# A change to a kernel

A Trainium2 kernel in raw Bass. Each change is traced through the code before it is run; then its result is given, and at the end why.

## The inputs

From the reference program:

~~~python
D_MODEL = 1024
BATCH = 1
SEQ = 1024
DEPTH = 2
CTX_LEN = 256
GRID_W = 64
F32 = jnp.float32
GLA_HEADS = 4
GLA_DK = 64
GLA_DV = 64
GLA_GATE_RANK = 16
GLA_GATE_NORM = 16.0
GLA_CHUNK = 64
DIFF_HEADS = 4
DIFF_DH = 32
DIFF_DV = 2 * DIFF_DH
SWA_HEADS = 8
SWA_KV_HEADS = 2
SWA_Q_PER_KV = SWA_HEADS // SWA_KV_HEADS
SWA_DH = 64
WINDOW = 128
BLOCK = 128
ROPE_BASE = 10000.0
GLA_QK_W = GLA_HEADS * GLA_DK
GLA_V_W = GLA_HEADS * GLA_DV
DIFF_QK_W = DIFF_HEADS * 2 * DIFF_DH
DIFF_V_W = DIFF_HEADS * DIFF_DV
SWA_Q_W = SWA_HEADS * SWA_DH
SWA_KV_W = SWA_KV_HEADS * SWA_DH
IN_SPLITS = (GLA_QK_W, GLA_QK_W, GLA_V_W, GLA_V_W, GLA_GATE_RANK, GLA_GATE_RANK,
             DIFF_QK_W, DIFF_QK_W, DIFF_V_W, SWA_Q_W, SWA_KV_W, SWA_KV_W)
IN_WIDTH = 2 * GLA_QK_W + 2 * GLA_V_W + 2 * GLA_GATE_RANK + 2 * DIFF_QK_W + DIFF_V_W + SWA_Q_W + 2 * SWA_KV_W
MIX_WIDTH = GLA_V_W + DIFF_V_W + SWA_Q_W
FFN_HIDDEN = ((8 * D_MODEL // 3 + 255) // 256) * 256
def setup_inputs(seed: int = 0) -> dict:
    key = jax.random.key(seed)
    ks = jax.random.split(key, 20)
    D = D_MODEL
    def nrm(k, shape, s):
        return jax.random.normal(k, shape, F32) * s
    return {
        'x': nrm(ks[0], (BATCH, SEQ, D), 1.0),
        'c': nrm(ks[1], (BATCH, D), 1.0),
        'ctx': nrm(ks[2], (BATCH, CTX_LEN, D), 1.0),
        'c_ctx': nrm(ks[3], (D,), 1.0),
        'w_ada': nrm(ks[4], (DEPTH, D, 6 * D), 0.5 * D ** -0.5),
        'b_ada': nrm(ks[5], (DEPTH, 6 * D), 0.02),
        'w_in': nrm(ks[6], (DEPTH, D, IN_WIDTH), D ** -0.5),
        'w_gla_gate': nrm(ks[7], (DEPTH, 2, GLA_GATE_RANK, GLA_QK_W), GLA_GATE_RANK ** -0.5),
        'b_gla_gate': nrm(ks[8], (DEPTH, 2, GLA_QK_W), 0.1),
        'gla_norm_g': 1.0 + nrm(ks[9], (DEPTH, GLA_DV), 0.02),
        'diff_lambda': nrm(ks[10], (DEPTH, 4, DIFF_DH), 0.1),
        'diff_norm_g': 1.0 + nrm(ks[11], (DEPTH, DIFF_DV), 0.02),
        'swa_sink': nrm(ks[12], (DEPTH, SWA_HEADS), 0.5),
        'w_out': nrm(ks[13], (DEPTH, MIX_WIDTH, D), MIX_WIDTH ** -0.5 * DN_BETA),
        'ln_g': 1.0 + nrm(ks[14], (DEPTH, 2, D), 0.02),
        'ln_b': nrm(ks[15], (DEPTH, 2, D), 0.02),
        'w_ffn_gate': nrm(ks[16], (DEPTH, D, FFN_HIDDEN), D ** -0.5),
        'w_ffn_up': nrm(ks[17], (DEPTH, D, FFN_HIDDEN), D ** -0.5),
        'w_ffn_down': nrm(ks[18], (DEPTH, FFN_HIDDEN, D), FFN_HIDDEN ** -0.5 * DN_BETA),
    }
def setup_inputs(seed=0):
    import zlib
    import numpy as np
    out = dict(_drawn_inputs(seed))
    spreads = {}
    factors = {'ctx': 5.035,
     'b_ada': 4.993,
     'w_gla_gate': 7.588,
     'b_gla_gate': 8.0,
     'gla_norm_g': 51.24,
     'diff_lambda': 8.0,
     'diff_norm_g': 44.266,
     'swa_sink': 200.0}
    for name, (base, spread) in spreads.items():
        noise = np.random.default_rng([zlib.crc32(name.encode()), seed]).standard_normal(out[name].shape)
        drawn = base * np.exp(spread * noise) if base else spread * noise
        out[name] = __import__('jax').numpy.asarray(drawn.astype(out[name].dtype))
    for name, factor in factors.items():
        out[name] = (out[name] * factor).astype(out[name].dtype)
    return out
~~~

## The kernel

This version passes the check below. Parts that the changes do not touch are left out, as marked.

~~~python
import math
from contextlib import ExitStack
import concourse.bass as bass
import concourse.mybir as mybir
F32 = mybir.dt.float32
F32R = mybir.dt.float32r
I32 = mybir.dt.int32
ALU = mybir.AluOpType
ACT = mybir.ActivationFunctionType
AX = mybir.AxisListType
P = 128
LAYERS = 2
D = 1024
KT = D // P
N_CTX, N_LAT = 256, 1024
T = N_CTX + N_LAT
CTX_TILES, LAT_TILES = N_CTX // P, N_LAT // P
TILES = CTX_TILES + LAT_TILES
BANK = 512
# ... lines 20 to 36 left out
NCH = T // CH
LEVELS = [64, 32, 16, 8, 4, 2, 1]
DIFF_HEADS, DIFF_DH = 4, 32
SWA_HEADS, SWA_Q_PER_KV, SWA_DH = 8, 4, 64
SWA_KEYS = N_CTX + 3 * P
# ... lines 42 to 56 left out
        self.r, self.units, self.before = r, units, before
# ... lines 58 to 76 left out
    def sem(name):
        return nc.alloc_semaphore(phase + name)
# ... lines 79 to 85 left out
        sb, ps, sem = allocators(nc, ctx, "ada_")
# ... lines 87 to 134 left out
def norm_tiles(nc, t, res, kind, layer, tiles, last):
    with nc.cleanup_on_exit(), ExitStack() as ctx:
        sb, ps, sem = allocators(nc, ctx, f"norm_{kind}{layer}_")
# ... lines 138 to 153 left out
        gate = sb(nm + "gate", [P, 2, D]) if post else None
# ... lines 155 to 157 left out
        scale = sb(nm + "scale", [P, 2, KT])
# ... lines 159 to 229 left out
        def _(sp):
# ... lines 231 to 235 left out
            def step(i, r, live):
# ... lines 237 to 242 left out
                if has_chunk(i, r - MUL, live, MUL):
                    u = r - MUL
                    l, cols = chunk(i, u)
                    bias = t["b_ada"][l:l + 1, cols].to_broadcast([2, BANK])
                    if not isinstance(i, int) or chunk_count(i, u) > 2:
                        wait_apart(sp, row_done, chunk_count(i, u) - 2, sp_passed)
                    sp.dma_start(aB[:, u % 2, :], bias).then_inc(bias_in[u % 2], 16)
# ... lines 250 to 307 left out
        def _(dve):
            if attn:
                for k in range(KT):
                    dve.wait_ge(wo_hi, k + 1)
                    dve.tensor_tensor(wolo[:, k, :], staging[k % NS], wohi[:, k, :].bitcast(F32), ALU.subtract).then_inc(wo_lo, 1)
            dve.wait_ge(const_in, const_loads)
            if modulated:
                dve.tensor_scalar(scale[:, streams[0]:2, :], scale[:, streams[0]:2, :], 1.0, None, ALU.add).then_inc(one_plus, 1)
# ... lines 316 to 327 left out
            def step(i, r, live):
                if post and live(SUM):
# ... lines 330 to 338 left out
                    dve.tensor_tensor(h[:, s, :], y, gate[:, stream(i, u), :], ALU.mult).then_inc(gated, 1)
# ... lines 340 to 372 left out
        def _(act):
# ... lines 374 to 381 left out
            def normalize(i, u, j, dst):
                s = u % 2
                act.wait_ge(mv_done[j], count(i, u))
                act.activation(sd[:, s, j:j + 1], mv[:, s, j, 1:2], ACT.Sqrt, bias=eps[:, 0:1]).then_inc(sd_done[j], 1)
# ... lines 386 to 388 left out
                act.activation(dst[:, s, :], h[:, s, :], ACT.Identity, scale=rstd[:, s, j:j + 1], bias=nmu[:, s, j:j + 1]).then_inc(normed[j], 1)
            def step(i, r, live):
# ... lines 391 to 395 left out
                if modulated and live(SPLIT):
                    u, s = r - SPLIT, (r - SPLIT) % 2
                    act.wait_ge(turned, count(i, u))
                    for k in range(KT):
                        m = act.activation(x[:, s, k * P:(k + 1) * P], TR[:, s, k, :], ACT.Identity,
                                           scale=scale[:, stream(i, u), k:k + 1], bias=shift[:, stream(i, u), k:k + 1])
# ... lines 402 to 408 left out
        def _(pool):
            pool.memset(eps[:, :], EPS).then_inc(eps_set, 1)
            for st in streams:
                if modulated:
                    for dst, at in ((shift, next_mod[1]), (scale, next_mod[2])):
                        pool.dma_start(dst[:, st, :], t["mod"][next_mod[0], 1 - st, at * D:(at + 1) * D].rearrange("(k p) -> p k", p=P)).then_inc(const_in, 16)
                if post:
                    pool.dma_start(gate[:, st, :], t["mod"][layer, 1 - st:2 - st, gate_at * D:(gate_at + 1) * D].to_broadcast([P, D])).then_inc(const_in, 16)
# ... lines 417 to 420 left out
            def step(i, r, live):
                if attn and live(0):
                    s = r % 2
                    pool.wait_ge(mix_hi, count(i, r))
                    pool.tensor_tensor(mlo[:, s, :, :], mix[:, 0, :, :], mhi[:, s, :, :].bitcast(F32), ALU.subtract).then_inc(mix_lo, 1)
# ... lines 426 to 429 left out
                if modulated and live(SPLIT):
# ... lines 431 to 433 left out
                    pool.tensor_tensor(ulo[:, :, at], x[:, s, :].rearrange("p (k n) -> p k n", k=KT), uhi[:, :, at].bitcast(F32), ALU.subtract).then_inc(u_lo, 1)
            stagger(pool, step)
def input_projection(nc, t, res, layer):
    with nc.cleanup_on_exit(), ExitStack() as ctx:
        sb, ps, sem = allocators(nc, ctx, f"in{layer}_")
# ... lines 439 to 484 left out
        def _(pool):
# ... lines 486 to 491 left out
            def split(n, i, s, first):
                pool.wait_ge(w_hi, n + 1)
                pool.tensor_tensor(wlo[:, s, :, :], raw[:, s, :].rearrange("p (k n) -> p k n", k=KT),
                                   whi[:, s, :, :].bitcast(F32), ALU.subtract).then_inc(w_ready, 1)
# ... lines 496 to 552 left out
        def _(dve):
            dve.wait_ge(rope_in, 32)
            def rope(n, i, s, table, first=False):
                m = n - PLAIN_TILES + 1
                x = stage[:, s, N_CTX:T]
                wait_apart(dve, evacuated, (n + 1) * NCHK, passed)
                dve.stream_shuffle(swap[:, s, :], x, MASK).then_inc(swapped, 1)
                dve.wait_ge(swapped, m)
                dve.tensor_tensor(x, x, cos[:, table, :], ALU.mult).then_inc(cos_done, 1)
                dve.tensor_tensor(swap[:, s, :], swap[:, s, :], sin[:, table, :], ALU.mult).then_inc(sin_done, 1)
                dve.wait_ge(cos_done, m)
                dve.wait_ge(sin_done, m)
                dve.tensor_tensor(x, x, swap[:, s, :], ALU.add).then_inc(roped, 1)
                dve.wait_ge(roped, m)
                if not first:
                    dve.wait_ge(stored_hl[s], (i - PLAIN_TILES // 2) * 32)
                dve.tensor_copy(shi[:, s, :], stage[:, s, :]).then_inc(out_hi, 1)
                dve.wait_ge(out_hi, m)
                dve.tensor_tensor(slo[:, s, :], stage[:, s, :], shi[:, s, :].bitcast(F32), ALU.subtract).then_inc(out_lo, 1)
            for s in range(2):
                rope(PLAIN_TILES + s, PLAIN_TILES // 2, s, 0, True)
            for lo, hi, table in ((T_DQ // 2 + 1, T_SQ // 2, 0), (T_SQ // 2, pairs, 1)):
                with dve.Fori(lo, hi) as i:
                    for s in range(2):
                        rope(i * 2 + s, i, s, table)
            rope(IN_TILES - 1, pairs, 0, 1)
def gated_linear_attention(nc, t, res, layer):
    with nc.cleanup_on_exit(), ExitStack() as ctx:
        sb, ps, sem = allocators(nc, ctx, f"gla{layer}_")
        nm = f"gla{layer}_"
        ident = res["ident"]
        H, STEPS, RING = 4, 5, 3
        NS = H * STEPS
        HALF = P // 2
        PAIRS = NCH // 2
        BACK = [1, 0] + list(range(NCH - 1, 1, -1))
        zs = sb(nm + "z", [P, T])
        wg = sb(nm + "wg", [P, 4, 2, HALF])
        lv = sb(nm + "levels", [P, 2 + len(LEVELS), P], F32R)
        ghi = sb(nm + "ghi", [P, NCH, 4 * P], F32R)
        glo = sb(nm + "glo", [P, NCH, 4 * P], F32R)
        kq = sb(nm + "kq", [P, 2, 2, T])
        E = sb(nm + "E", [P, 2, 2, T])
        X = sb(nm + "X", [P, RING, T])
        XAB = sb(nm + "XAB", [P, 2, 2, T])
        A = sb(nm + "A", [P, 2, NCH, P])
        V = sb(nm + "V", [P, NCH, 2 * P])
        KT_ = sb(nm + "KeT", [P, NCH, P])
        S = sb(nm + "S", [P, 2, NCH, HALF])
        dec = sb(nm + "dec", [P, 2, NCH])
        masks = sb(nm + "masks", [P, 10, HALF], I32)
        out = sb(nm + "out", [P, 2, T])
        go = sb(nm + "go", [P, 2, T])
        zero = sb(nm + "zero", [P, BANK], F32R)
        normg = sb(nm + "normg", [P, 1])
        block_mean = sb(nm + "block_mean", [P, P])
        eps = sb(nm + "eps", [P, 1])
        sd = sb(nm + "sd", [P, 2, 2 * NCH])
        rs = sb(nm + "rs", [P, 2, 2 * NCH])
        U = ps(nm + "unit", [P, 2, 3 * BANK])
        DP = ps(nm + "dist", [P, 2, BANK])
        load = {n: sem(f"gla_{n}_in") for n in ("z", "w", "lv", "v", "mask", "go", "g", "bm")}
        kq_in = [sem(f"kq_in{s}") for s in range(2)]
        tables, tables_set = 2 + len(LEVELS), sem("tables_set")
# ... lines 617 to 622 stand in the diff
        silu_done, gate_ready, squared, rs_done, og_done, stored = (
# ... lines 624 to 631 stand in the diff
            order.append(name)
            taker.append((engine, takes))
        for g in range(NS):
            h, p = divmod(g, STEPS)
            if p == 0:
                if h:
                    plan(("output", h - 1), "act", 1)
                plan(("keys", h), "act", 2)
                plan(("diagonal", h), "dve", 1)
            elif p == 1:
                plan(("level", h, 0), "act", 2)
                plan(("states", h), "dve", NCH - 1)
                plan(("level", h, 1), "act", 4)
            else:
                for l in range(2 * p - 2, min(2 * p, len(LEVELS))):
                    plan(("level", h, l), "dve", 2)
                if h == 2 and p == 3:
                    plan(("mean", 0), "act", 1)
                if h == 2 and p == 4:
                    plan(("root", 0), "dve", 1)
        for name, engine in ((("output", H - 1), "act"), (("mean", 1), "act"), (("root", 1), "dve")):
            plan(name, engine, 1)
        at = {name: n for n, name in enumerate(order)}
        def taken(name):
            engine = taker[at[name]][0]
            return sum(k for e, k in taker[:at[name] + 1] if e == engine)
        def left(name):
            return sum({"keys": 1, "level": 1, "diagonal": 1, "output": 4}.get(x[0], 0) for x in order[:at[name]])
        def made(name):
            return at[name] + 1
        pieces = [[range(4 * k, min(4 * k + 4, NCH)) for k in range(3)] if g % STEPS == 4 else [range(2 * k, 2 * k + 2) for k in range(PAIRS)]
                  for g in range(NS)]
        first_piece = [sum(len(x) for x in pieces[:g]) for g in range(NS + 1)]
        def levels_of(g):
            h, p = divmod(g, STEPS)
            return [] if p == 0 else list(range(2 * p - 2, min(2 * p, len(LEVELS))))
        def x_before(g):
            return sum(len(levels_of(j)) or 1 for j in range(g))
        def x_count(h, l):
            return x_before(h * STEPS + 1 + l // 2) + l % 2 + 1
        def ab_count(h):
            return x_before(h * STEPS) + 1
        def level_number(h, l):
            return h * len(LEVELS) + l
        def fslot(s, c):
            return U[:, s, c * HALF:(c + 1) * HALF]
        def bslot(s, c):
            return U[:, s, 3 * BANK - T // 2 + c * HALF:3 * BANK - T // 2 + (c + 1) * HALF]
        def chunk(c):
            return slice(c * P, (c + 1) * P)
        def halves(ap, m):
            return ap.rearrange("p (n h m) -> p n h m", h=2, m=m)
        UP, DOWN = slice(0, HALF), slice(HALF, P)
        @block.sync
        def _(sp):
            for base in (0, 64):
                sp.dma_start(zs[base:base + GATE_RANK, :], proj[T_Z * P:T_Z * P + GATE_RANK, 0:T]).then_inc(load["z"], 16)
                rows = slice(T_Z * P + GATE_RANK, T_Z * P + 2 * GATE_RANK)
                sp.dma_start(zs[base + GATE_RANK:base + 2 * GATE_RANK, 1:T], proj[rows, 0:T - 1]).then_inc(load["z"], 16)
                sp.dma_start(zs[base + GATE_RANK:base + 2 * GATE_RANK, 0:1], proj[rows, T - 1:T]).then_inc(load["z"], 16)
            sp.wait_ge(wg_zero, 1)
            for base in (0, 64):
                for d in range(2):
                    sp.dma_start(wg[base + d * GATE_RANK:base + (d + 1) * GATE_RANK, :, d, :],
                                 t["w_gate"][layer, d].rearrange("r (h k) -> r h k", h=H)).then_inc(load["w"], 16)
                    sp.dma_start(wg[base + 32:base + 33, :, d, :], t["b_gate"][layer, d:d + 1, :].rearrange("a (h k) -> a h k", h=H)).then_inc(load["w"], 16)
            sp.dma_start(out[:, :, :], proj[T_GV * P:(T_GV + 2) * P, 0:T].rearrange("(i p) n -> p i n", p=P)).then_inc(load["v"], 16)
            sp.dma_start(X[:, 2, 0:tables * P].rearrange("p (l n) -> p l n", n=P), t["gla_levels"]).then_inc(load["lv"], 16)
            def keys_and_queries(h):
                for rows, a, b in ((UP, T_GK, T_GQ), (DOWN, T_GQ, T_GK)):
                    for which, tile in ((0, a), (1, b)):
                        sp.dma_start(kq[rows, h % 2, which, :], proj[tile * P + h * HALF:tile * P + (h + 1) * HALF, 0:T]).then_inc(kq_in[h % 2], 16)
            keys_and_queries(0)
            keys_and_queries(1)
            sp.dma_start(go[:, :, :], proj[T_GO * P:(T_GO + 2) * P, 0:T].rearrange("(i p) n -> p i n", p=P)).then_inc(load["go"], 16)
            sp.dma_start(masks[:, :, :], t["gla_masks"]).then_inc(load["mask"], 16)
            sp.dma_start(block_mean[:, :], t["block_mean"]).then_inc(load["bm"], 16)
            for half in range(2):
                sp.dma_start(normg[half * 64:(half + 1) * 64, :], t["gla_norm_g"][layer].rearrange("(p a) -> p a", a=1)).then_inc(load["g"], 16)
            for h in range(2, H):
                sp.wait_ge(unit_done, made(("diagonal", h - 2)))
                sp.wait_ge(x_dve, x_count(h - 2, len(LEVELS) - 1))
                sp.wait_ge(x_pool, x_count(h - 2, len(LEVELS) - 1))
                keys_and_queries(h)
            for i in range(2):
                sp.wait_ge(dve_took, taken(("root", i)))
                sp.dma_start(t["mix"][i * P:(i + 1) * P, :], out[:, i, :]).then_inc(stored, 16)
            sp.wait_ge(stored, 32)
        @block.gpsimd
        def _(pool):
            pool.memset(wg[:, :, :, :], 0.0).then_inc(wg_zero, 1)
            pool.wait_ge(wg_zero, 1)
            for n, base in enumerate((0, 64)):
                pool.memset(zs[base + 32:base + 33, :], 1.0).then_inc(ones_set, 1)
                pool.wait_ge(ones_set, n + 1)
            pool.memset(S[:, :, :, :], 0.0).then_inc(zeroed, 1)
            pool.memset(dec[:, :, :], 0.0).then_inc(zeroed, 1)
            pool.memset(eps[:, :], EPS).then_inc(eps_set, 1)
# ... lines 730 to 736 stand in the diff
                if h >= 2:
                    pool.wait_ge(dve_took, taken(("states", h - 2)))
                if h:
                    pool.wait_ge(x_pool, x_before(h * STEPS))
                pool.tensor_copy(dec[UP, h % 2, 1:9], ends[UP, 1:9]).then_inc(dec_done, 1)
                pool.wait_ge(dec_done, 3 * h + 1)
                pool.tensor_copy(dec[DOWN, h % 2, 1:2], ends[DOWN, 0:1]).then_inc(dec_done, 1)
                pool.wait_ge(dec_done, 3 * h + 2)
                pool.tensor_copy(dec[DOWN, h % 2, 2:9], ends[DOWN, 9:2:-1]).then_inc(dec_done, 1)
                pool.wait_ge(dec_done, 3 * h + 3)
            for g in range(NS):
                h, p = divmod(g, STEPS)
                pool.wait_ge(e_done, first_piece[g + 1])
                if p == 0:
                    pool.wait_ge(kq_in[h % 2], 64 * (h // 2 + 1))
                    if h >= 2:
                        pool.wait_ge(unit_done, made(("output", h - 2)))
                    decays(h)
                    pool.tensor_tensor(XAB[:, h % 2, 1, :], E[:, g % 2, 1, :], kq[:, h % 2, 0, :], ALU.mult).then_inc(x_pool, 1)
                for l in levels_of(g):
                    m, v = LEVELS[l], level_number(h, l)
                    if v >= RING:
                        pool.wait_ge(unit_done, made(("level",) + divmod(v - RING, len(LEVELS))))
                    pool.tensor_tensor(halves(X[:, v % RING, :], m)[:, :, 0, :], halves(E[:, g % 2, l % 2, :], m)[:, :, 0, :],
                                       halves(kq[:, h % 2, 0, :], m)[:, :, 0, :], ALU.mult).then_inc(x_pool, 1)
        @block.tensor
        def _(pe):
            pe.wait_ge(load["z"], 96)
            pe.wait_ge(load["w"], 128)
# ... lines 766 to 772 stand in the diff
                                   wg[rows, :, :, :].rearrange("p h d k -> p (h d k)"), start=True, stop=True)
                mm.then_inc(logits, 1)
            pe.wait_ge(load["v"], 16)
            n = 0
            for i in range(2):
                for c0 in range(0, NCH, 4):
                    if n >= 2:
                        pe.wait_ge(v_copied, n - 1)
                    for c in range(c0, min(c0 + 4, NCH)):
                        mm = pe.transpose(DP[:, n % 2, (c - c0) * P:(c - c0 + 1) * P], out[:, i, chunk(c)], ident[:, :])
                    mm.then_inc(v_turned, 1)
                    n += 1
            pe.wait_ge(v_copied, 6)
            pe.wait_ge(tables_set, 2)
            def distances(g, k):
                if g >= NS or k >= len(pieces[g]):
                    return
                h, p = divmod(g, STEPS)
                w = P if p == 4 else 2 * P
                q = first_piece[g] + k
                if q >= 2:
                    pe.wait_ge(e_done, q - 1)
                for a, c in enumerate(pieces[g][k]):
                    if g == 0:
                        pe.wait_ge(glo_done, c // 2 + 1)
                    piece = DP[:, q % 2, a * w:(a + 1) * w]
                    table = lv[:, :, :].rearrange("p l n -> p (l n)")[:, 2 * p * P:2 * p * P + w]
                    pe.matmul(piece, ghi[:, c, chunk(h)], table, start=True, stop=False)
                    mm = pe.matmul(piece, glo[:, c, chunk(h)], table, start=False, stop=True)
                mm.then_inc(d_done, 1)
            def slot(name):
                n = at[name]
                if n >= 2:
                    pe.wait_ge(act_took if taker[n - 2][0] == "act" else dve_took, taken(order[n - 2]))
                return n % 2
            def keys(h):
                s = slot(("keys", h))
                pe.wait_ge(x_dve, ab_count(h))
                pe.wait_ge(x_pool, ab_count(h))
                for c in range(NCH):
                    if c == 8:
                        pe.wait_ge(bank_left, left(("keys", h)) + 1)
                    pe.transpose(fslot(s, c), XAB[UP, h % 2, 1, chunk(c)], ident[UP, UP])
                    mm = pe.transpose(bslot(s, c), XAB[DOWN, h % 2, 0, chunk(c)], ident[DOWN, DOWN])
                    if c == 1:
                        mm.then_inc(bank_left, 1)
                mm.then_inc(unit_done, 1)
            def diagonal(h):
                s = slot(("diagonal", h))
                for c in range(PAIRS):
                    if c == 4:
                        pe.wait_ge(bank_left, left(("diagonal", h)) + 1)
                    for rows, c_ in ((UP, c), (DOWN, c + PAIRS)):
                        mm = pe.matmul(U[:, s, chunk(c_)], kq[rows, h % 2, 0, chunk(c_)], kq[rows, h % 2, 1, chunk(c_)], start=True, stop=True)
                    if c == 2:
                        mm.then_inc(bank_left, 1)
                mm.then_inc(unit_done, 1)
            def states(h):
                s = slot(("states", h))
                pe.wait_ge(act_took, taken(("keys", h)))
                for j in range(NCH - 1):
                    for rows, c in ((UP, j), (DOWN, BACK[j])):
                        mm = pe.matmul(U[rows, s, j * HALF:(j + 1) * HALF], KT_[:, c, rows], V[:, c, h * HALF:(h + 1) * HALF], start=True, stop=True)
                mm.then_inc(unit_done, 1)
            def level(h, l):
# ... lines 838 to 841 left out
                for c in range(NCH):
                    x = X[:, v % RING, chunk(c)]
# ... lines 844 to 850 left out
            def output(h):
# ... lines 852 to 855 left out
                for t0, tn in ((0, BANK), (BANK, BANK), (2 * BANK, T - 2 * BANK)):
                    pe.matmul(U[:, s, t0:t0 + tn], zero[:, 0:P], zero[:, 0:tn], start=True, stop=False, skip_group_check=True)
                fence = left(("output", h))
                for k in range(NCH):
                    f, b = k, (k + PAIRS) % NCH
                    if f in (4, 8):
                        pe.wait_ge(bank_left, fence + (1 if f == 4 else 3))
                    if f > 0:
                        mm = pe.matmul(U[rows, s, chunk(f)], S[UP, h % 2, f, :], XAB[UP, h % 2, 0, chunk(f)],
# ... lines 865 to 868 left out
                        pe.wait_ge(bank_left, fence + (2 if b == 0 else 4))
                    if b != 1:
                        mm = pe.matmul(U[rows, s, chunk(b)], S[DOWN, h % 2, BACK.index(b), :], XAB[DOWN, h % 2, 1, chunk(b)],
                                       start=False, stop=False, skip_group_check=True)
                        if b in (7, 9):
                            mm.then_inc(bank_left, 1)
                for c in range(NCH):
                    mm = pe.matmul(U[rows, s, chunk(c)], V[:, c, h * HALF:(h + 1) * HALF], A[:, h % 2, c, :], start=False, stop=True, skip_group_check=True)
                mm.then_inc(unit_done, 1)
            def mean(i):
                s = slot(("mean", i))
                pe.wait_ge(squared, i + 1)
                for c in range(NCH):
                    mm = pe.matmul(U[:, s, 2 * c:2 * c + 2], square[:, chunk(c)], block_mean[:, 0:P:HALF], start=True, stop=True)
                mm.then_inc(unit_done, 1)
            def root(i):
                s = slot(("root", i))
                pe.wait_ge(rs_done, i + 1)
                for c in range(NCH):
                    for half, rows in enumerate((UP, DOWN)):
                        spread = rs[:, i, 2 * c + half:2 * c + half + 1].to_broadcast([P, HALF])
                        mm = pe.matmul(U[rows, s, chunk(c)], spread, ident[:, :], start=True, stop=True)
                mm.then_inc(unit_done, 1)
            for g in range(2):
                for k in range(len(pieces[g])):
                    distances(g, k)
            pe.wait_ge(load["bm"], 16)
            for g in range(NS):
                h, p = divmod(g, STEPS)
                distances(g + 2, 0)
                distances(g + 2, 1)
                if p == 0:
                    if h:
                        output(h - 1)
                    distances(g + 2, 2)
                    keys(h)
                    distances(g + 2, 3)
                    diagonal(h)
                elif p == 1:
                    level(h, 0)
                    distances(g + 2, 2)
                    states(h)
                    distances(g + 2, 3)
                    level(h, 1)
                else:
                    level(h, 2 * p - 2)
                    distances(g + 2, 2)
                    distances(g + 2, 3)
                    if p < 4:
                        level(h, 2 * p - 1)
                    if h == 2 and p == 3:
                        mean(0)
                    if h == 2 and p == 4:
                        root(0)
                distances(g + 2, 4)
            output(H - 1)
            mean(1)
            root(1)
        @block.scalar
# ... lines 928 to 941 stand in the diff
                q = first_piece[g] + k
                act.wait_ge(d_done, q + 1)
                if k == 0 and g >= 2:
                    act.wait_ge(x_dve, x_before(g - 1))
                    act.wait_ge(x_pool, x_before(g - 1))
                    if (g - 2) % STEPS == 0:
                        act.wait_ge(dec_done, 3 * ((g - 2) // STEPS + 1))
                c0, n = pieces[g][k][0], len(pieces[g][k])
                if g % STEPS == 4:
                    act.activation(E[:, g % 2, 0, c0 * P:(c0 + n) * P], DP[:, q % 2, 0:n * P], ACT.Exp, scale=1.0 / GATE_NORM).then_inc(e_done, 1)
                else:
                    act.activation(E[:, g % 2, :, c0 * P:(c0 + n) * P].rearrange("p l (c n) -> p c l n", n=P),
                                   DP[:, q % 2, :].rearrange("p (c l n) -> p c l n", c=2, l=2), ACT.Exp, scale=1.0 / GATE_NORM).then_inc(e_done, 1)
            def take_output(h):
                act.wait_ge(unit_done, made(("output", h)))
                rows = slice(HALF * (h % 2), HALF * (h % 2) + HALF)
                act.activation(out[rows, h // 2, :], U[rows, at[("output", h)] % 2, 0:T], ACT.Copy, scale=0.125).then_inc(act_took, 1)
            def take_keys(h):
                s = at[("keys", h)] % 2
                act.wait_ge(unit_done, made(("keys", h)))
                if h:
                    act.wait_ge(unit_done, made(("states", h - 1)))
                act.copy(KT_[:, :, UP], U[:, s, 0:T // 2].rearrange("p (c n) -> p c n", n=HALF)).then_inc(act_took, 1)
                act.copy(KT_[:, :, DOWN], U[:, s, 3 * BANK - T // 2:3 * BANK].rearrange("p (c n) -> p c n", n=HALF)).then_inc(act_took, 1)
            def take_level(h, l):
                m, s = LEVELS[l], at[("level", h, l)] % 2
                act.wait_ge(unit_done, made(("level", h, l)))
                act.wait_ge(dve_took, taken(("diagonal", h)))
                f = U[:, s, 0:T // 2].rearrange("p (c n) -> p c n", n=HALF)
                b = U[:, s, 3 * BANK - T // 2:3 * BANK].rearrange("p (c n) -> p c n", n=HALF)
                for n in range(HALF // m):
                    lo, hi, cols = slice(2 * m * n, 2 * m * n + m), slice(2 * m * n + m, 2 * m * n + 2 * m), slice(m * n, m * n + m)
                    act.copy(A[lo, h % 2, :, hi], f[lo, :, cols]).then_inc(act_took, 1)
                    act.copy(A[hi, h % 2, :, lo], b[hi, :, cols]).then_inc(act_took, 1)
            def take_mean(i):
                act.wait_ge(unit_done, made(("mean", i)))
                act.activation(sd[:, i, :], U[:, at[("mean", i)] % 2, 0:2 * NCH], ACT.Sqrt, bias=eps[:, 0:1]).then_inc(act_took, 1)
            def squares(i):
                act.wait_ge(act_took, taken(("output", 2 * i + 1)))
                if i:
                    act.wait_ge(unit_done, made(("mean", i - 1)))
                act.activation(square[:, :], out[:, i, :], ACT.Square).then_inc(squared, 1)
            for g in range(2):
                for k in range(len(pieces[g])):
                    exponential(g, k)
            for g in range(NS):
                h, p = divmod(g, STEPS)
                exponential(g + 2, 0)
                exponential(g + 2, 1)
                if p == 0 and h:
                    take_output(h - 1)
                if p == 1:
                    take_level(h, 0)
                exponential(g + 2, 2)
                if p == 0:
                    take_keys(h)
                exponential(g + 2, 3)
                if p == 1:
                    take_level(h, 1)
                if h == 2 and p == 1:
                    squares(0)
                if h == 2 and p == 3:
                    act.wait_ge(eps_set, 1)
                    take_mean(0)
                exponential(g + 2, 4)
                if h == 0 and p == 4:
                    act.wait_ge(load["go"], 16)
                    act.activation(go[:, :, :], go[:, :, :], ACT.Silu).then_inc(silu_done, 1)
            take_output(H - 1)
            squares(1)
            take_mean(1)
        @block.vector
        def _(dve):
            dve.wait_ge(load["lv"], 16)
            dve.tensor_copy(lv[:, :, :], X[:, 2, 0:tables * P].rearrange("p (l n) -> p l n", n=P)).then_inc(tables_set, 1)
# ... lines 1017 to 1028 stand in the diff
                    k = min(4, NCH - c0)
# ... lines 1030 to 1035 stand in the diff
                h, p = divmod(g, STEPS)
                ls = levels_of(g)
                if k >= max(1, len(ls)):
                    return
                dve.wait_ge(e_done, first_piece[g + 1])
                if p == 0:
                    dve.wait_ge(kq_in[h % 2], 64 * (h // 2 + 1))
                    if h >= 2:
                        dve.wait_ge(unit_done, made(("output", h - 2)))
                    dve.tensor_tensor(XAB[:, h % 2, 0, :], E[:, g % 2, 0, :], kq[:, h % 2, 1, :], ALU.mult).then_inc(x_dve, 1)
                else:
                    l = ls[k]
                    m, v = LEVELS[l], level_number(h, l)
                    if v >= RING:
                        dve.wait_ge(unit_done, made(("level",) + divmod(v - RING, len(LEVELS))))
                    dve.tensor_tensor(halves(X[:, v % RING, :], m)[:, :, 1, :], halves(E[:, g % 2, l % 2, :], m)[:, :, 1, :],
                                      halves(kq[:, h % 2, 1, :], m)[:, :, 1, :], ALU.mult).then_inc(x_dve, 1)
            def take_diagonal(h):
                s = at[("diagonal", h)] % 2
                dve.wait_ge(unit_done, made(("diagonal", h)))
                if h >= 2:
                    dve.wait_ge(unit_done, made(("output", h - 2)))
                dve.scalar_tensor_tensor(A[:, h % 2, :, :], U[:, s, 0:T].rearrange("p (c n) -> p c n", n=P), 2.0,
                                         ident[:, :].rearrange("p (a n) -> p a n", a=1).to_broadcast([P, NCH, P]), ALU.mult, ALU.mult).then_inc(dve_took, 1)
            def take_states(h):
                s, r = at[("states", h)] % 2, h % 2
                dve.wait_ge(unit_done, made(("states", h)))
                dve.wait_ge(dec_done, 3 * (h + 1))
                if h >= 2:
                    dve.wait_ge(unit_done, made(("output", h - 2)))
                for j in range(NCH - 1):
                    if j:
                        dve.wait_ge(dve_took, taken(("states", h)) - NCH + 1 + j)
                    dve.scalar_tensor_tensor(S[:, r, j + 1, :], S[:, r, j, :], dec[:, r, j:j + 1], U[:, s, j * HALF:(j + 1) * HALF],
                                             ALU.mult, ALU.add).then_inc(dve_took, 1)
            def take_level(h, l):
                m, s = LEVELS[l], at[("level", h, l)] % 2
                name = ("level", h, l)
                dve.wait_ge(unit_done, made(name))
                dve.wait_ge(act_took, taken(("level", h, 1)))
                shape = [P, NCH, HALF // m, m]
                for d in range(2):
                    dve.wait_ge(dve_took, taken(name) - 2 + d)
                    data = U[:, s, 0:T // 2] if d == 0 else U[:, s, 3 * BANK - T // 2:3 * BANK]
                    mask = masks[:, 2 * (l - 2) + d:2 * (l - 2) + d + 1, :].rearrange("p a (n m) -> p a n m", m=m).to_broadcast(shape)
                    dve.copy_predicated(A[:, h % 2, :, :].rearrange("p c (n a m) -> p c n a m", a=2, m=m)[:, :, :, 1 - d, :], mask,
                                        data.rearrange("p (c n m) -> p c n m", c=NCH, m=m)).then_inc(dve_took, 1)
            def gate_output(i):
                dve.wait_ge(act_took, taken(("output", 2 * i + 1)))
                dve.wait_ge(squared, i + 1)
                dve.wait_ge(gate_ready, 1)
                dve.tensor_tensor(out[:, i, :], out[:, i, :], go[:, i, :], ALU.mult).then_inc(og_done, 1)
            def reciprocals(i):
                dve.wait_ge(act_took, taken(("mean", i)))
                dve.reciprocal(rs[:, i, :], sd[:, i, :]).then_inc(rs_done, 1)
            def take_root(i):
                dve.wait_ge(unit_done, made(("root", i)))
                dve.wait_ge(og_done, i + 1)
                dve.tensor_tensor(out[:, i, :], out[:, i, :], U[:, at[("root", i)] % 2, 0:T], ALU.mult).then_inc(dve_took, 1)
            weigh(0, 0)
# ... lines 1096 to 1126 left out
def sliding_window_attention(nc, t, res, layer, tiles):
    with nc.cleanup_on_exit(), ExitStack() as ctx:
        sb, ps, sem = allocators(nc, ctx, f"swa{layer}_")
# ... lines 1130 to 1132 left out
        LAG, RING, PTS = 2, 3, 3
        VT = TILES + 1
        scale = SWA_DH ** -0.5
# ... lines 1136 to 1142 left out
        bias = sb(nm + "bias", [P, 3, SWA_KEYS])
# ... lines 1144 to 1198 left out
        def _(pool):
            pool.dma_start(vT[:, :], t["proj"][T_SV * P:(T_SV + 1) * P, :]).then_inc(v_in, 16)
            pool.dma_start(sink[:, :], t["swa_sink"][layer:layer + 1, :].to_broadcast([P, H])).then_inc(sink_in, 16)
            pool.dma_start(bias[:, :, :], t["swa_bias"].rearrange("a p n -> p a n")).then_inc(bias_in, 16)
# ... lines 1203 to 1265 left out
        def _(act):
# ... lines 1267 to 1269 left out
            def exponential(n, j):
# ... lines 1271 to 1276 left out
                act.activation(pr[:, n % RING, j, 0:keys], sneg[:, u % 2, 0:keys], ACT.Exp, bias=neg[:, n % RING, j:j + 1],
                               scale=-1.0, accum_out=den[:, n % RING, j:j + 1]).then_inc(exp_done, 1)
# ... lines 1279 to 1284 left out
            def sink_weight(n):
                act.wait_ge(sarg_done, n + 1)
                act.activation(es[:, n % RING, :], sarg[:, n % RING, :], ACT.Exp).then_inc(es_done, 1)
# ... lines 1288 to 1315 left out
        def _(dve):
            dve.wait_ge(sink_in, 16)
            dve.tensor_scalar(nsink[:, :], sink[:, :], -1.0, None, ALU.mult).then_inc(nsink_done, 1)
            for g, (a, n) in enumerate(VG):
                dve.wait_ge(v_hi, g + 1)
                dve.tensor_tensor(Vhl[:, a:a + n, :, 1, :], TR[:, g % 2, 0:n * P].rearrange("p (c g f) -> p c g f", g=2, f=SWA_DH),
                                  Vhl[:, a:a + n, :, 0, :].bitcast(F32), ALU.subtract).then_inc(v_lo, 1)
            dve.wait_ge(nsink_done, 1)
            dve.wait_ge(bias_in, 16)
            def shift(n, j):
# ... lines 1326 to 1334 left out
                dve.tensor_tensor_reduce(sneg[:, u % 2, 0:keys], SC[:, u % 2, 256:256 + keys], bias[:, variant(tile), 0:keys], -scale,
# ... lines 1336 to 1349 left out
            def low(m, c):
                x = first_turn[m] + c
                dve.wait_ge(hi_done, x + 1)
                dve.tensor_tensor(plo[:, x % PTS, :], TR[:, x % 2, :], phi[:, x % PTS, :].bitcast(F32), ALU.subtract).then_inc(lo_done, 1)
# ... lines 1354 to 1371 left out
def differential_attention(nc, t, res, layer, tiles):
    with nc.cleanup_on_exit(), ExitStack() as ctx:
        sb, ps, sem = allocators(nc, ctx, f"diff{layer}_")
# ... lines 1375 to 1380 left out
        scale = DIFF_DH ** -0.5
# ... lines 1382 to 1403 left out
        E = sb(nm + "e", [P, 2, 2, T])
# ... lines 1405 to 1453 left out
        def _(pe):
# ... lines 1455 to 1503 left out
            for i in range(2):
                pe.wait_ge(sq_done, i + 1)
                for a, n in KEYCH:
                    n = min(n, tn - a)
                    if n > 0:
                        mm = pe.matmul(SC[:, i, a:a + n], block_mean[:, :], E[:, 0, i, a:a + n], start=True, stop=True)
                mm.then_inc(mean_done, 1)
        @block.scalar
        def _(act):
# ... lines 1513 to 1516 left out
            act.activation(lexp[:, :], lsum[:, :], ACT.Exp).then_inc(lam_exp, 1)
            act.wait_ge(eps_set, 1)
            def step(i, r, live):
                keys = (CTX_TILES if is_ctx(i) else TILES) * P
                def exponentials(c):
# ... lines 1522 to 1524 left out
                    act.activation(E[:, r % 2, c, 0:keys], SC[:, c, 0:keys], ACT.Exp, bias=ng[:, c:c + 1], scale=scale,
# ... lines 1526 to 1544 left out
            for i in range(2):
                act.activation(E[:, 0, i, 0:tn], oT[:, i, t0:t0 + tn], ACT.Square).then_inc(sq_done, 1)
            for i in range(2):
                act.wait_ge(mean_done, i + 1)
                act.activation(E[:, 1, i, 0:tn], SC[:, i, 0:tn], ACT.Sqrt, bias=eps[:, 0:1]).then_inc(rms_done, 1)
        @block.gpsimd
        def _(pool):
# ... lines 1552 to 1558 left out
            def step(i, r, live):
                keys = (CTX_TILES if is_ctx(i) else TILES) * P
                if live(1):
# ... lines 1562 to 1567 left out
                    pool.tensor_scalar(W[:, u % 2, 0:keys], E[:, u % 2, 0, 0:keys], rden[:, u % 2, 0:1], 1.0, ALU.mult, ALU.mult).then_inc(w0_done, 1)
            stagger(pool, step)
        @block.vector
        def _(dve):
# ... lines 1572 to 1576 left out
            dve.reduce_sum(lsum[:, :], lprod[:, :, :], AX.X).then_inc(lam, 1)
            dve.wait_ge(lam_exp, 1)
            dve.tensor_tensor(ldiff[:, :], lexp[:, 1:2], lexp[:, 0:1], ALU.subtract).then_inc(lam, 1)
# ... lines 1580 to 1582 left out
            def step(i, r, live):
                keys = (CTX_TILES if is_ctx(i) else TILES) * P
                for c in range(2):
                    if live(0):
                        n = 2 * (done(i, r) - 1) + c + 1
                        dve.wait_ge(scores, n)
                        dve.reduce_max(mx[:, c:c + 1], SC[:, c, 0:keys], AX.X).then_inc(max_done, 1)
                        dve.wait_ge(max_done, n)
                        dve.tensor_scalar(ng[:, c:c + 1], mx[:, c:c + 1], -scale, None, ALU.mult).then_inc(neg_done, 1)
# ... lines 1592 to 1597 left out
                if live(1):
# ... lines 1599 to 1601 left out
                    dve.scalar_tensor_tensor(W[:, b, 0:keys], E[:, b, 1, 0:keys], r1[:, b:b + 1], W[:, b, 0:keys], ALU.mult, ALU.add).then_inc(w_done, 1)
# ... lines 1603 to 1608 left out
            for i in range(2):
                o = oT[:, i, t0:t0 + tn]
                dve.wait_ge(rms_done, i + 1)
                dve.reciprocal(E[:, 1, i, 0:tn], E[:, 1, i, 0:tn]).then_inc(inv_done, 1)
                dve.wait_ge(inv_done, i + 1)
                dve.scalar_tensor_tensor(o, o, g1[:, 0:1], E[:, 1, i, 0:tn], ALU.mult, ALU.mult).then_inc(normed, 1)
def swiglu(nc, t, res, layer, chunks):
    with nc.cleanup_on_exit(), ExitStack() as ctx:
        sb, ps, sem = allocators(nc, ctx, f"ffn{layer}_")
# ... lines 1618 to 1630 left out
        GT = ps(nm + "gate", [P, 3, BANK])
# ... lines 1632 to 1691 left out
        def _(pool):
            pool.memset(Y[:, :, :], 0.0).then_inc(y_zero, 1)
            def split(g, j):
                pool.wait_ge(w_hi, g * 6 + j + 1)
                pool.tensor_tensor(wlo[:, j % 3, :], raw[:, j % 3, :], whi[:, j % 3, :].bitcast(F32), ALU.subtract).then_inc(w_ready, 1)
            def hidden(g, f):
                for c, (t0, tn) in enumerate(chunks):
# ... lines 1699 to 1702 left out
                    pool.tensor_tensor(hlo[:, f, t0:t0 + tn], hf[:, c, 0:tn], hhi[:, f, t0:t0 + tn].bitcast(F32), ALU.subtract).then_inc(hid_ready, 1)
# ... lines 1704 to 1761 left out
def build(nc, t):
    with ExitStack() as outer:
        outer.enter_context(nc.allow_non_contiguous_dma(reason="columns of modulation and gate biases: a few KB"))
# ... lines 1765 to 1798 left out
def constants():
# ... lines 1800 to 1810 left out
    for which, dim in enumerate((DIFF_DH, SWA_DH)):
# ... lines 1812 to 1832 left out
    bias = np.zeros((3, P, SWA_KEYS), f)
    left, right = bias[:, :, N_CTX:N_CTX + P], bias[:, :, N_CTX + 2 * P:]
# ... lines 1835 to 1838 left out
    out["swa_bias"] = bias
# ... lines 1840 to 1880 left out
~~~

## The check

Each version is built for the chip and then run in the instruction-level simulator with its race detector on. The run must end, and the outputs must be finite and agree with the reference within bounds. A version can fail by a data race, a semaphore race, a deadlock, NaN or inf, wrong values, a read of memory that it has not written, or a refusal by the build. The simulator fills memory that was never written with NaN and refuses most reads of bytes that still belong to an earlier tile. The race detector takes semaphore waits and drains, with what follows from them, as order. Queue order serves between TensorE's matmuls and transposes, except in the row-tile case below; on another engine it does not order a compute instruction's write after an earlier compute instruction's read, whatever the distance. It also counts as data races, when nothing orders them, two engines on one PSUM bank and 32-partition quadrant, reads included; two matmuls from different row tiles of one tiling mode into one bank and quadrant; and two Pool instructions in which different Q7 cores both read or both write the same 16 partitions, the cores being counted from each operand's start partition. A wait on an engine's compute instruction covers its earlier compute instructions. Most reads of SBUF or PSUM bytes last written under another tensor's name are refused, padding included.

## Change 1, to the kernel above

~~~diff
--- before.py
+++ after.py
@@ -617,6 +617,7 @@
         wg_zero, ones_set, zeroed, eps_set = sem("wg_zero"), sem("ones_set"), sem("zeroed"), sem("eps_set")
         logits, abs_done, exp_of_abs, log_done = sem("logits"), sem("abs_done"), sem("exp_of_abs"), sem("log_done")
         g_done, ghi_done, glo_done = sem("g_done"), sem("ghi_done"), sem("glo_done")
+        min_done = sem("min_done")
         v_turned, v_copied = sem("v_turned"), sem("v_copied")
         d_done, e_done, x_dve, x_pool, dec_done = sem("d_done"), sem("e_done"), sem("x_dve"), sem("x_pool"), sem("dec_done")
         unit_done, act_took, dve_took, bank_left = sem("unit_done"), sem("act_took"), sem("dve_took"), sem("bank_left")
@@ -624,8 +625,8 @@
             sem("silu_done"), sem("gate_ready"), sem("squared"), sem("rs_done"), sem("og_done"), sem("stored"))
         block = ctx.enter_context(nc.Block())
         proj = t["proj"]
-        absx = X[:, 0:2, 0:2 * BANK]
-        gate = XAB[:, 0, :, 0:2 * BANK]
+        absx = E[:, :, :, :].rearrange("p a b n -> p (a b n)").rearrange("p (j n) -> p j n", j=PAIRS)
+        gate = XAB[:, :, :, :].rearrange("p a b n -> p (a b n)").rearrange("p (j n) -> p j n", j=PAIRS)
         square = zs
         order, taker = [], []
         def plan(name, engine, takes):
@@ -730,7 +731,7 @@
             pool.wait_ge(zeroed, 2)
             for j in range(PAIRS):
                 pool.wait_ge(ghi_done, j + 1)
-                pool.tensor_tensor(glo[:, 2 * j:2 * j + 2, :], gate[:, j % 2, :].rearrange("p (c n) -> p c n", c=2),
+                pool.tensor_tensor(glo[:, 2 * j:2 * j + 2, :], gate[:, j, :].rearrange("p (c n) -> p c n", c=2),
                                    ghi[:, 2 * j:2 * j + 2, :].bitcast(F32), ALU.subtract).then_inc(glo_done, 1)
             def decays(h):
                 ends = E[:, h * STEPS % 2, 0, :].rearrange("p (c n) -> p c n", n=P)[:, :, P - 1]
@@ -766,7 +767,7 @@
             pe.wait_ge(ones_set, 2)
             for j in range(PAIRS):
                 if j >= 2:
-                    pe.wait_ge(g_done, j - 1)
+                    pe.wait_ge(min_done, j - 1)
                 for half in range(2):
                     rows = slice(64 * half, 64 * half + 33)
                     mm = pe.matmul(U[:, j % 2, half * BANK:(half + 1) * BANK], zs[rows, chunk(2 * j + half)],
@@ -928,14 +929,13 @@
         def _(act):
             for j in range(PAIRS):
                 act.wait_ge(logits, j + 1)
-                if j >= 2:
-                    act.wait_ge(g_done, j - 1)
-                x = absx[:, j % 2, :]
-                act.activation(x, U[:, j % 2, 0:2 * BANK], ACT.Abs).then_inc(abs_done, 1)
+                act.activation(absx[:, j, :], U[:, j % 2, 0:2 * BANK], ACT.Abs).then_inc(abs_done, 1)
+            for j in range(PAIRS):
                 act.wait_ge(abs_done, j + 1)
-                act.activation(x, x, ACT.Exp, scale=-1.0).then_inc(exp_of_abs, 1)
+                act.activation(absx[:, j, :], absx[:, j, :], ACT.Exp, scale=-1.0).then_inc(exp_of_abs, 1)
+            for j in range(PAIRS):
                 act.wait_ge(exp_of_abs, j + 1)
-                act.activation(x, x, ACT.Ln, bias=1.0).then_inc(log_done, 1)
+                act.activation(absx[:, j, :], absx[:, j, :], ACT.Ln, bias=1.0).then_inc(log_done, 1)
             def exponential(g, k):
                 if g >= NS or k >= len(pieces[g]):
                     return
@@ -1017,12 +1017,8 @@
             dve.wait_ge(zeroed, 2)
             dve.tensor_copy(zero[:, :].rearrange("p (c n) -> p c n", n=HALF), S[:, 0, 0:BANK // HALF, :]).then_inc(tables_set, 1)
             for j in range(PAIRS):
-                dve.wait_ge(log_done, j + 1)
-                if j >= 2:
-                    dve.wait_ge(glo_done, j - 1)
-                dve.scalar_tensor_tensor(gate[:, j % 2, :], U[:, j % 2, 0:2 * BANK], 0.0, absx[:, j % 2, :], ALU.min, ALU.subtract).then_inc(g_done, 1)
-                dve.wait_ge(g_done, j + 1)
-                dve.tensor_copy(ghi[:, 2 * j:2 * j + 2, :], gate[:, j % 2, :].rearrange("p (c n) -> p c n", c=2)).then_inc(ghi_done, 1)
+                dve.wait_ge(abs_done, j + 1)
+                dve.tensor_scalar(gate[:, j, :], U[:, j % 2, 0:2 * BANK], 0.0, None, ALU.min).then_inc(min_done, 1)
             n = 0
             for i in range(2):
                 for c0 in range(0, NCH, 4):
@@ -1030,6 +1026,12 @@
                     dve.wait_ge(v_turned, n + 1)
                     dve.tensor_copy(V[:, c0:c0 + k, i * P:(i + 1) * P], DP[:, n % 2, 0:k * P].rearrange("p (c f) -> p c f", f=P)).then_inc(v_copied, 1)
                     n += 1
+            for j in range(PAIRS):
+                dve.wait_ge(min_done, j + 1)
+                dve.wait_ge(log_done, j + 1)
+                dve.tensor_tensor(gate[:, j, :], gate[:, j, :], absx[:, j, :], ALU.subtract).then_inc(g_done, 1)
+                dve.wait_ge(g_done, j + 1)
+                dve.tensor_copy(ghi[:, 2 * j:2 * j + 2, :], gate[:, j, :].rearrange("p (c n) -> p c n", c=2)).then_inc(ghi_done, 1)
             def weigh(g, k):
                 if g >= NS:
                     return
~~~

### Trace

Step 1. The diff, hunk by hunk.
- Hunk 1: new semaphore `min_done`.
- Hunk 2: `absx` leaves `X[:, 0:2, ...]` and becomes all of `E`, flattened to [P, PAIRS, n]. `gate` leaves `XAB[:, 0]` and becomes all of `XAB`, flattened the same way.
- Hunk 3: the Pool split into `glo` reads `gate[:, j, :]` instead of `gate[:, j % 2, :]`.
- Hunk 4: TensorE's logits loop waits on `min_done`, not `g_done`, before reusing a slot of `U`.
- Hunk 5: ScalarE runs three loops, Abs, then Exp, then Ln, over `absx[:, j, :]`; its `g_done` wait goes.
- Hunk 6: VectorE's first loop takes only `min(U, 0)` into `gate`; the `log_done` and `glo_done` waits go.
- Hunk 7: the subtraction and the `ghi` copy move behind the V copies.

Step 2. Shapes. T = 1280. `CH` is in an omitted line, but `chunk(c)` is P wide and `A` is [P, 2, NCH, P] read against `U[..., 0:T]`, so NCH = 10 and PAIRS = 5. `E` and `XAB` each hold 2·2·1280 = 5120 elements per partition, which is 5·1024. So `absx[:, j, :]` is flat 1024j to 1024j+1024, matching `U[:, j % 2, 0:2 * BANK]`. The shapes agree, and no tensor grows.

Step 3. Is `U` reused safely with the new wait? At j = 2, TensorE does `pe.wait_ge(min_done, 1)`. That increment comes from the min of j = 0, which first did `dve.wait_ge(abs_done, 1)`. Both readers of slot 0 are therefore finished. At j = 4 the value is 3, covering j = 2. ScalarE's Abs and VectorE's min read the same banks one after the other, ordered by `abs_done`, so no two engines meet on a bank. `tensor_scalar` has one PSUM input and an fp32 SBUF output, which is legal for VectorE. Closed.

Step 4. Can the new order deadlock? VectorE performs five mins, which need logits and Abs only. Then it waits `v_turned`; TensorE reaches the transposes after its logits loop, which needs `min_done` up to 3. TensorE then waits `v_copied` at 6, and VectorE's six copies need nothing later. The subtractions need `log_done` 1 to 5 from ScalarE, whose three loops precede `exponential`. Pool needs `ghi_done`, and `distances(0, k)` needs `glo_done`. No cycle appears.

Step 5. Is the in-place chain ordered on ScalarE? Exp of j waits `abs_done` j+1; Ln of j waits `exp_of_abs` j+1. The same bytes are touched in each case, so each in-place pass is ordered. VectorE's subtraction waits `min_done` j+1 and `log_done` j+1, and writes `gate` in place. The `ghi` copy waits `g_done`. Pool reads `gate` after `ghi_done`, which follows. All reads have a writer under the names `E` and `XAB`, so no unwritten read arises here.

Step 6. Does the new place of `gate` meet a later write of `XAB`? The first is in `weigh(0, 0)`: `dve.wait_ge(e_done, first_piece[g + 1])`, which is 5. `e_done` 5 needs `d_done` 5, which needs chunks 8 and 9, so `glo_done` 5. Every Pool read of `gate` is over. Pool's own write into `XAB[:, 0, 1, :]` also follows `e_done` 5. This closes for all five slices.

Step 7. Does the new place of `absx` meet a later write of `E`? The first writer is `exponential(0, 0)`, printed without an added wait: `act.wait_ge(d_done, q + 1)` with q = 0, since the extra waits apply only for `g >= 2`. It writes `E[:, g % 2, :, c0 * P:(c0 + n) * P]` with c0 = 0 and n = 2, so both values of the third index. The flat ranges are 0 to 256 and 1280 to 1536.
The range 0 to 256 lies in `absx[:, 0, :]`. The range 1280 to 1536 lies in `absx[:, 1, :]`, which is flat 1024 to 2048.

Step 8. What does `d_done` 1 guarantee? `distances(0, 0)` covers chunks 0 and 1, and each does `pe.wait_ge(glo_done, c // 2 + 1)`, which is 1. `glo_done` 1 follows `ghi_done` 1, which follows `g_done` 1, the subtraction of j = 0. Before that TensorE waited `v_copied` 6 and `tables_set` 2, both from VectorE instructions earlier than any subtraction. Nothing in the chain reaches `g_done` 2.

Step 9. The subtraction of j = 1 is `dve.tensor_tensor(gate[:, j, :], gate[:, j, :], absx[:, j, :], ALU.subtract)`. It comes after the `ghi` copy of j = 0 on VectorE, so `ghi_done` 1 does not cover it. It reads flat 1024 to 2048 of `E`, while ScalarE may write 1280 to 1536. No semaphore connects the two, and the Trainium skill's architecture page says engines run in parallel and synchronize only through semaphores. This is an unordered read and write of the same bytes.
If the write came first, the gate of pair 1 would be wrong as well.
ScalarE's own Ln of j = 1 also touches those bytes, and the chain through `log_done` 1 covers only the Ln of j = 0.

Step 10. Do the other pieces overlap? Piece k writes 256k to 256k+256 and 1280+256k to 1536+256k, with `glo_done` k+1 guaranteed. For k = 1 the second range is 1536 to 1792, in j = 1, covered by 2. For k = 2 it is 1792 to 2048, j = 1. For k = 3 it is 2048 to 2304, j = 2, covered by 4. For k = 4 the ranges are 1024 to 1280 and 2304 to 2560, j = 1 and 2, covered by 5. For g = 1 the pieces follow `glo_done` 5 in TensorE's order. Only piece 0 is exposed.

Step 11. What of `X`, which `absx` has left? The level tables load into `X[:, 2, ...]` as before, and slots 0 and 1 now get their first writes from the level products, each half written by Pool or VectorE. No earlier data was expected there, so this adds no fault.

Step 12. Weighing. The arithmetic, slot reuse and progress hold up. The single fault is the aliasing of the second plane of `E` with `absx[:, 1, :]`: `exponential(0, 0)` is released by the first pair alone, while the second pair's subtraction is still owed its read. The missing order is present on every schedule, whatever the timing, so the forecast is that the race detector reports a data race on `E` between ScalarE and VectorE.

Verdict before the run: it fails with a data race (chance of passing: 4 in 100).

### Result

The version failed with a data race.

~~~text
RaceCondition: Single-core race (core 0)
WRITE(gla0_E) without proper synchronization with prior op READ(gla0_E) which is DVE instruction #147, but this WRITE is only synchronized with DVE instructions through #146.
Prior Instruction I-3891 : DVE TensorTensor wait:S[gla0_log_done]>=2 out=[dt.float32@gla0_XAB_set+1024:[[5120, 128], [1, 1024]]] in=[dt.float32@gla0_XAB_set+1024:[[5120, 128], [1, 1024]], dt.float32@gla0_E_set+1024:[[5120, 128], [1, 1024]]] op=AluOpType.subtract  update:S[gla0_g_done]++1
Current Instruction I-3558 : ACT Activation wait:S[gla0_d_done]>=1 out=[dt.float32@gla0_E_set:[[5120, 128], [128, 2], [1280, 2], [1, 128]]] in=[dt.float32@gla0_dist_set:[[1024, 128], [1, 512]], 0, 0.0625, 0] func=ActivationFunctionType.Exp  update:S[gla0_e_done]++1
~~~

## Trying a fix

Steps 7 to 9 found this fault. ScalarE's `exponential(0, 0)` (I-3558), released by `gla0_d_done` 1, writes `gla0_E`. DVE instruction #147 (I-3891), the subtraction of j = 1, reads it from offset 1024, but the order reaches only #146. ScalarE needs `g_done` 2 first.

~~~diff
--- before.py
+++ after.py
@@ -937,4 +937,5 @@
                 act.wait_ge(exp_of_abs, j + 1)
                 act.activation(absx[:, j, :], absx[:, j, :], ACT.Ln, bias=1.0).then_inc(log_done, 1)
+            act.wait_ge(g_done, 2)
             def exponential(g, k):
                 if g >= NS or k >= len(pieces[g]):
~~~

`g_done` 2 puts the first exponential after the subtraction of pair 1 and, through `log_done` 2, after its Ln. Later pieces are held by `glo_done`, as step 10 counts. No cycle arises: all five Ln passes precede the wait, and VectorE's V copies and subtractions need no exponential. Increments 3 to 5 follow the counted ones on VectorE. The remaining risk is a second fault that this race hid, in a left-out line or later use of `XAB`. Chance of passing: 93 in 100.

The patched version passed the check.

The pass confirms that `act.wait_ge(g_done, 2)` orders the first exponential after pair 1's subtraction, and that no second fault was hidden from this check; the patched version was not run on a chip. The patch cures the fault and keeps the three ScalarE loops and the new buffers. It gives up only the start of that exponential beside the subtraction. The same wait could stand in `exponential` for `g == 0` and `k == 0`.

## Why change 1 failed

The rule comes from the Trainium skill's architecture page: engines synchronize only through semaphores, and unsynced access to the same memory is a real hazard. Before the change `absx` lived in `X`, so the early exponentials could write `E` on `d_done` alone. A chip could subtract exponentials where logarithms belong; no chip run is shown here, so how often is not known.

The trace in hindsight. The forecast before the first run was right, and steps 7 to 9 decided it. Recounted: PAIRS is 5, the V copies number 6, `first_piece[1]` is 5, and pieces 1 to 4 need `glo_done` 2 to 5, which cover their slices, so "Only piece 0 is exposed" holds, and a wait for two subtractions is enough. Step 2 rested on a left-out line for `CH` and inferred NCH = 10; the row of 5120 and the slice of 1024 in the message agree. The pass of the patched version bears out steps 4 and 6 for the simulator only.

To carry over. When scratch data moves into a buffer that a later phase fills, map the later writer's strided ranges onto the scratch slices and check that its wait covers the last reader of every slice it touches, not only the slice that released it.
